# A change to a kernel

A Trainium2 kernel in Tile for eight cores. Each change is traced through the code before it is run; then its result is given, and at the end why.

## The reference

~~~python
import math
import jax, jax.numpy as jnp
from jax import lax
import numpy as np
D_MODEL = 1024
BATCH = 1
SEQ = 2048
DEPTH = 1
MIX_WIDTH = D_MODEL
ATT_WIDTH = MIX_WIDTH // 2
POOL_WIDTH = MIX_WIDTH - ATT_WIDTH
HEAD_DIM = 64
N_Q_HEADS = ATT_WIDTH // HEAD_DIM
N_KV_HEADS = 2
Q_PER_KV = N_Q_HEADS // N_KV_HEADS
KV_WIDTH = N_KV_HEADS * HEAD_DIM
Q_BLOCK = 128
GRID_W = 64
AXIS_ROPE_DIM = HEAD_DIM // 2
ROPE_THETA = 10000.0
POOL_WINDOWS = (2, 4, 8, 16)
N_POOL_GROUPS = len(POOL_WINDOWS)
POOL_GROUP_DIM = POOL_WIDTH // N_POOL_GROUPS
IN_PROJ_WIDTH = ATT_WIDTH + 2 * KV_WIDTH + POOL_WIDTH
D_FF = 2816
CONV_W = 3
N_MOD = 6
EPS = 1e-6
kernel_name = "hybrid_gqa_pool_convffn_adaln_block"
def rmsnorm(x, g):
    xf = x.astype(jnp.float32)
    y = xf * lax.rsqrt(jnp.mean(xf * xf, axis=-1, keepdims=True) + EPS)
    return (y * g.astype(jnp.float32)).astype(x.dtype)
def axial_rope_tables(T):
    rows = T // GRID_W
    row = jnp.repeat(jnp.arange(rows), GRID_W).astype(jnp.float32)
    col = jnp.tile(jnp.arange(GRID_W), rows).astype(jnp.float32)
    inv = 1.0 / (ROPE_THETA ** (jnp.arange(0, AXIS_ROPE_DIM, 2, dtype=jnp.float32) / AXIS_ROPE_DIM))
    ang_r = row[:, None] * inv[None, :]
    ang_c = col[:, None] * inv[None, :]
    return jnp.cos(ang_r), jnp.sin(ang_r), jnp.cos(ang_c), jnp.sin(ang_c)
def rotate_chunk(u, cos, sin):
    half = AXIS_ROPE_DIM // 2
    u1, u2 = u[..., :half], u[..., half:]
    cos = cos[None, :, None, :]
    sin = sin[None, :, None, :]
    return jnp.concatenate([u1 * cos - u2 * sin, u2 * cos + u1 * sin], axis=-1)
def apply_axial_rope(u, tables):
    cr, sr, cc, sc = tables
    uf = u.astype(jnp.float32)
    out = jnp.concatenate([rotate_chunk(uf[..., :AXIS_ROPE_DIM], cr, sr),
                           rotate_chunk(uf[..., AXIS_ROPE_DIM:], cc, sc)], axis=-1)
    return out.astype(u.dtype)
def blocked_gqa(q, k, v):
    B, T = q.shape[0], q.shape[1]
    nb = T // Q_BLOCK
    q = q * jnp.asarray(1.0 / math.sqrt(HEAD_DIM), q.dtype)
    qb = q.reshape(B, nb, Q_BLOCK, N_KV_HEADS, Q_PER_KV, HEAD_DIM).transpose(1, 0, 2, 3, 4, 5)
    def one_block(qblk):
        s = jnp.einsum('bqkgd,bskd->bkgqs', qblk, k).astype(jnp.float32)
        p = jax.nn.softmax(s, axis=-1).astype(v.dtype)
        return jnp.einsum('bkgqs,bskd->bqkgd', p, v)
    o = lax.map(one_block, qb)
    return o.transpose(1, 0, 2, 3, 4, 5).reshape(B, T, N_Q_HEADS * HEAD_DIM)
def centred_mean_minus_self(u, w):
    B, T, C = u.shape
    uf = u.astype(jnp.float32)
    S = jnp.concatenate([jnp.zeros((B, 1, C), jnp.float32), jnp.cumsum(uf, axis=1)], axis=1)
    t = jnp.arange(T)
    lo = jnp.maximum(t - w // 2, 0)
    hi = jnp.minimum(t + w // 2 - 1, T - 1)
    win = S[:, hi + 1] - S[:, lo]
    cnt = (hi - lo + 1).astype(jnp.float32)[None, :, None]
    return (win / cnt - uf).astype(u.dtype)
def pool_mixer(u, w_pool, pool_scale):
    B, T, _ = u.shape
    ug = u.reshape(B, T, N_POOL_GROUPS, POOL_GROUP_DIM)
    pooled = jnp.stack([centred_mean_minus_self(ug[:, :, g], POOL_WINDOWS[g])
                        for g in range(N_POOL_GROUPS)], axis=2)
    mixed = jnp.einsum('btgc,gcd->btgd', pooled, w_pool)
    return mixed.reshape(B, T, POOL_WIDTH) * pool_scale
def conv_gated_ffn(h, w_up, conv_w, conv_b, w_down):
    u = h @ w_up
    up = jnp.pad(u, ((0, 0), (1, 1), (0, 0)))
    u = up[:, :-2] * conv_w[0] + up[:, 1:-1] * conv_w[1] + up[:, 2:] * conv_w[2] + conv_b
    gate, val = u[..., :D_FF], u[..., D_FF:]
    return (jax.nn.silu(gate) * val) @ w_down
def setup_float32(seed: int = 0) -> dict:
    key = jax.random.key(0)
    ks = jax.random.split(key, 16)
    f32 = jnp.float32
    nrm = lambda k, shape, s: jax.random.normal(k, shape, f32) * s
    return {
        "x": nrm(ks[0], (BATCH, SEQ, D_MODEL), 1.0),
        "c": nrm(ks[1], (BATCH, D_MODEL), 1.0),
        "w_ada": nrm(ks[2], (DEPTH, D_MODEL, N_MOD * D_MODEL), 0.5 * D_MODEL ** -0.5),
        "b_ada": nrm(ks[3], (DEPTH, N_MOD * D_MODEL), 0.01),
        "norm1_g": 1.0 + nrm(ks[4], (DEPTH, D_MODEL), 0.02),
        "w_in": nrm(ks[5], (DEPTH, D_MODEL, IN_PROJ_WIDTH), D_MODEL ** -0.5),
        "q_norm_g": 1.0 + nrm(ks[6], (DEPTH, HEAD_DIM), 0.02),
        "k_norm_g": 1.0 + nrm(ks[7], (DEPTH, HEAD_DIM), 0.02),
        "w_pool": nrm(ks[8], (DEPTH, N_POOL_GROUPS, POOL_GROUP_DIM, POOL_GROUP_DIM), POOL_GROUP_DIM ** -0.5),
        "pool_scale": 1.0 + nrm(ks[9], (DEPTH, POOL_WIDTH), 0.1),
        "w_out": nrm(ks[10], (DEPTH, MIX_WIDTH, D_MODEL), MIX_WIDTH ** -0.5),
        "norm2_g": 1.0 + nrm(ks[11], (DEPTH, D_MODEL), 0.02),
        "w_up": nrm(ks[12], (DEPTH, D_MODEL, 2 * D_FF), D_MODEL ** -0.5),
        "conv_w": nrm(ks[13], (DEPTH, CONV_W, 2 * D_FF), CONV_W ** -0.5),
        "conv_b": nrm(ks[14], (DEPTH, 2 * D_FF), 0.01),
        "w_down": nrm(ks[15], (DEPTH, D_FF, D_MODEL), D_FF ** -0.5),
    }
def reference_float32(x, c, w_ada, b_ada, norm1_g, w_in, q_norm_g, k_norm_g, w_pool, pool_scale,
              w_out, norm2_g, w_up, conv_w, conv_b, w_down):
    B, T, D = x.shape
    tables = axial_rope_tables(T)
    c_act = jax.nn.silu(c)
    for l in range(DEPTH):
        mod = c_act @ w_ada[l] + b_ada[l]
        sh1, sc1, g1, sh2, sc2, g2 = [m[:, None, :] for m in jnp.split(mod, N_MOD, axis=-1)]
        h = rmsnorm(x, norm1_g[l]) * (1.0 + sc1) + sh1
        proj = h @ w_in[l]
        o0 = ATT_WIDTH
        o1 = o0 + KV_WIDTH
        o2 = o1 + KV_WIDTH
        q = proj[..., :o0].reshape(B, T, N_Q_HEADS, HEAD_DIM)
        k = proj[..., o0:o1].reshape(B, T, N_KV_HEADS, HEAD_DIM)
        v = proj[..., o1:o2].reshape(B, T, N_KV_HEADS, HEAD_DIM)
        u_pool = proj[..., o2:]
        q = apply_axial_rope(rmsnorm(q, q_norm_g[l]), tables)
        k = apply_axial_rope(rmsnorm(k, k_norm_g[l]), tables)
        att = blocked_gqa(q, k, v)
        pool = pool_mixer(u_pool, w_pool[l], pool_scale[l])
        mix = jnp.concatenate([att, pool], axis=-1) @ w_out[l]
        x = x + g1 * mix
        h2 = rmsnorm(x, norm2_g[l]) * (1.0 + sc2) + sh2
        x = x + g2 * conv_gated_ffn(h2, w_up[l], conv_w[l], conv_b[l], w_down[l])
    return x
_drawn_inputs = setup_float32
def setup_float32(seed=0):
    import zlib
    import numpy as np
    out = dict(_drawn_inputs(seed))
    spreads = {}
    factors = {'b_ada': 5.252,
     'norm1_g': 8.0,
     'q_norm_g': 8.0,
     'k_norm_g': 8.0,
     'pool_scale': 2.97,
     'norm2_g': 8.0,
     'conv_b': 34.441}
    for name, (base, spread) in spreads.items():
        noise = np.random.default_rng([zlib.crc32(name.encode()), seed]).standard_normal(out[name].shape)
        drawn = base * np.exp(spread * noise) if base else spread * noise
        out[name] = __import__('jax').numpy.asarray(drawn.astype(out[name].dtype))
    for name, factor in factors.items():
        out[name] = (out[name] * factor).astype(out[name].dtype)
    return out
def setup_inputs():
    return {k: jnp.asarray(v).astype(jnp.bfloat16) for k, v in setup_float32(0).items()}
def reference(**inputs):
    out = reference_float32(**{k: v.astype(jnp.float32) for k, v in inputs.items()})
    return jax.tree.map(lambda v: v.astype(jnp.bfloat16), out)
~~~

## The kernel

This version passes the check below. Parts that the changes do not touch are left out, as marked.

~~~python
import numpy as np
import concourse.bass as bass
from concourse import mybir
from concourse.libnrt import PhysicalAddress, get_dma_mask_from_physical, logical_to_physical_core_id
F32 = mybir.dt.float32
BF = mybir.dt.bfloat16
FH = mybir.dt.float16
ACT = mybir.ActivationFunctionType
ALU = mybir.AluOpType
AX = mybir.AxisListType
NC = 8
T = 2048
D = 1024
TL = T // NC
KC = D // 128
DFF = 2816
MF = DFF // 128
EPS = 1e-6
GRP = [list(range(NC))]
WINS = (2, 4, 8, 16)
MA = 16
WARM = 18
MSC = 128.0
MSC2 = float(np.array([MSC, MSC], np.float16).view(np.float32)[0])
def input_shard_spec():
    sh = ("core_a", "core_b", "hbm")
    return {"c": (None, sh), "w_ada": (None, sh, None)}
ORDER = list(range(0, 64)) + list(range(192, 256)) + list(range(64, 192))
# ... lines 29 to 57 left out
def kernel(tc, ins, outs):
# ... lines 59 to 65 left out
    def after(inst, prev):
        tc.add_manual_dep(inst.ins, prev.ins.name, sync_dep, reason="order of loads")
        return inst
    with (
        tc.sbuf_pool(name="c", bufs=1) as cp,
        tc.sbuf_pool(name="xw", bufs=1, reuse_waits="tile") as xp,
        tc.sbuf_pool(name="uw", bufs=1, reuse_waits="tile") as up_,
    ):
        pid = nc.sync.partition_id()
# ... lines 75 to 79 left out
        ep = ep_cm.__enter__()
        def banks(tag, n, bufs):
            return lambda name=tag, dt=F32: pp.tile([128, n * (512 if dt == F32 else 1024)], dt, name=name, tag=tag, bufs=bufs)
        psA, psB, psV, psT = banks("a", 2, 2), banks("b", 1, 2), banks("v", 1, 1), banks("t", 1, 1)
        mk = ep.tile([128, TL], FH, name="mk")
        mva = ep.tile([128, 2, 2, 65], BF, name="mva")
        KA = xp.tile([128, NC, 2, TL], FH, name="KA", offset=32768)
        VA = ep.tile([128, NC, 260], BF, name="VA")
        qA = [ep.tile([128, 4, 2, 128], FH, name=f"qA{t}") for t in range(2)]
        zt = [ep.tile([128, 128], FH, name=f"z{i}") for i in range(2)]
        hx = cp.tile([128, 10, 16], BF, name="hx")
        mhalf = cp.tile([128, 8], F32, name="mhalf")
        def constants():
            nc.vector.memset(mhalf[:], -0.5)
            nc.vector.memset(mva[:], 1.0)
            for t in range(2):
                nc.vector.memset(qA[t][64:128, :, 0, :], 0.0)
                nc.vector.memset(qA[t][0:64, :, 1, :], 0.0)
                nc.vector.memset(zt[t][:], 0.0)
                nc.vector.memset(hx[:, 9 * t, :], 0.0)
        x = ins["x"]
        one = cp.tile([128, 1], F32, name="one")
        nc.vector.memset(one[:], 1.0)
        warm = cp.tile([128, 1], F32, name="warm")
        nc.scalar.activation(warm[:], one[:], ACT.Exp)
        constants()
        c_sb = cp.tile([128, 1], BF, name="c_sb")
        nc.sync.dma_start(out=c_sb[:], in_=ins["c"][:, :].rearrange("o p -> p o"))
        wa = xp.tile([128, 6 * D], BF, name="wa", offset=0)
        nc.sync.dma_start(out=wa[:, 0 : 2 * D], in_=ins["w_ada"][0, :, 0 : 2 * D])
        xt = [cp.tile([128, D], BF, name=f"xt{i}") for i in range(2)]
        xh = cp.tile([16, D], BF, name="xh")
        tab = cp.tile([128, 384], F32, name="tab")
        base = nc.sync.snap(pid * TL)
        nc.sync.dma_start(out=xt[0][0:64, :], in_=x[0, bass.ds(base, 64), :])
        nc.sync.dma_start(out=xt[0][64:128, :], in_=x[0, bass.ds(base + 192, 64), :])
        nc.sync.dma_start(out=xt[1][:, :], in_=x[0, bass.ds(base + 64, 128), :])
        nc.scalar.dma_start(out=tab[:], in_=tab_d[bass.ds(nc.scalar.snap(pid_a * 128), 128), :])
        hl = nc.scalar.snap((pid_a * TL + (T - 8)) % T)
# ... lines 119 to 123 left out
        r1 = cp.tile([68, 128], BF, name="r1")
        r2 = cp.tile([128, 128], BF, name="r2")
        r3 = cp.tile([48, 128], BF, name="r3")
        gqk = cp.tile([128, 2, 64], BF, name="gqk")
        cwr = ins["conv_w"][0].flatten().rearrange("(a b) -> a b", b=128)
        rows = lambda a: a.rearrange("(a b) -> a b", b=128)
        nc.gpsimd.dma_start(out=r1[0:48, :], in_=rows(ins["b_ada"][0, :]))
        nc.gpsimd.dma_start(out=r1[48:56, :], in_=rows(ins["norm1_g"][0, :]))
        nc.gpsimd.dma_start(out=r1[56:64, :], in_=rows(ins["norm2_g"][0, :]))
        nc.gpsimd.dma_start(out=r1[64:68, :], in_=rows(ins["pool_scale"][0, :]))
        nc.gpsimd.dma_start(out=gqk[:, 1, :], in_=ins["k_norm_g"][0:1, :].to_broadcast([128, 64]))
        nc.gpsimd.dma_start(out=gqk[:, 0, :], in_=ins["q_norm_g"][0:1, :].to_broadcast([128, 64]))
        wi = xp.tile([128, KC, 1280], BF, name="wi", offset=12288)
        wiv = ins["w_in"][0].rearrange("(k p) n -> p k n", p=128)
        nc.sync.dma_start(out=wi[:, :, 512:768], in_=wiv[:, :, 512:768])
        ce = cp.tile([128, 1], F32, name="ce")
        nc.scalar.activation(ce[:], c_sb[:], ACT.Exp, scale=-1.0)
        nc.vector.tensor_scalar(ce[:], ce[:], 1e38, 1.0, ALU.min, ALU.add)
        cr = cp.tile([128, 1], F32, name="cr")
        nc.vector.reciprocal(cr[:], ce[:])
        ca = cp.tile([128, 1], FH, name="ca")
# ... lines 145 to 147 left out
        idh = cp.tile([128, 128], FH, name="idh")
        nc.vector.tensor_copy(idh[:], idf)
        idb = cp.tile([128, 128], BF, name="idb")
        nc.vector.tensor_copy(idb[:], idf)
        sel = cp.tile([8, 8, 128], FH, name="sel")
        nc.gpsimd.tensor_copy(sel[:], idf[0:8, 0:8].unsqueeze(2).to_broadcast([8, 8, 128]))
        mods = cp.tile([128, 48], F32, name="mods")
        ptl = cp.tile([128, 48], F32, name="ptl")
        pta = [cp.tile([128, NC, 16], F32, name="pta0"), cp.tile([128, NC, 32], F32, name="pta1")]
        def ada_mm(i):
            lo, hi = ((0, 16), (16, 48))[i]
            ps = psV("ada")
            for t in range(lo, hi):
                nc.tensor.matmul(ps[:, t : t + 1], lhsT=wa[:, t * 128 : (t + 1) * 128], rhs=ca[:], start=True, stop=True)
            (nc.vector.tensor_copy if i == 0 else nc.scalar.copy)(ptl[:, lo:hi], ps[:, lo:hi])
        def ada_ag(i):
            lo, hi = ((0, 16), (16, 48))[i]
            with tc.collective(replica_groups=GRP, shared_outs=[pta[i][:]], sems=1) as cc:
                inc = cc.remote_dma_broadcast_einops(pta[i][:], ptl[:, lo:hi], remote_sem=cc.sems[0], repeat="R p f -> S p R f")
                trig = cc.last_trigger
                cc.wait_inc(cc.sems[0], inc, acquire=[pta[i][:]])
            return trig
        def ada_sum(i):
            lo, hi = ((0, 16), (16, 48))[i]
            nc.vector.tensor_reduce(mods[:, lo:hi], pta[i][:].rearrange("p r t -> p t r"), AX.X, ALU.add)
            nc.vector.tensor_add(mods[:, lo:hi], mods[:, lo:hi], cols[:, lo:hi])
        cols = cp.tile([128, 68], F32, name="cols")
        cwc = cp.tile([128, 176], F32, name="cwc")
        pst = psT("rt", BF)
        nc.tensor.transpose(pst[:, 0:68], r1[:, :], idb[0:68, 0:68])
        nc.vector.tensor_copy(cols[:], pst[:, 0:68])
        ada_mm(0)
        wps = psA("warm")
        for i in range(WARM):
            nc.tensor.matmul(wps[:, 0:256], lhsT=wa[:, 0:128], rhs=wa[:, 0:256], start=True, stop=True)
        trig = ada_ag(0)
        ada_sum(0)
        for o in (0, 256):
            after(nc.sync.dma_start(out=wi[:, :, o : o + 256], in_=wiv[:, :, o : o + 256]), trig)
        after(nc.sync.dma_start(out=wa[:, 2 * D : 6 * D], in_=ins["w_ada"][0, :, 2 * D : 6 * D]), trig)
        for o in (768, 1024):
            after(nc.sync.dma_start(out=wi[:, :, o : o + 256], in_=wiv[:, :, o : o + 256]), trig)
        band = up_.tile([128, 2, 4, TL], FH, name="band", offset=57344)
        bandh = up_.tile([16, 4, TL], FH, name="bandh", offset=61440)
        after(nc.sync.dma_start(out=band[:], in_=band_d[bass.ds(nc.sync.snap(pid * 128), 128), :].rearrange("p (t g q) -> p t g q", t=2, g=4)), trig)
        after(nc.sync.dma_start(out=bandh[:], in_=bandh_d[bass.ds(nc.sync.snap(pid * 16), 16), :].rearrange("p (g q) -> p g q", g=4)), trig)
        wpl = cp.tile([128, 4, 128], BF, name="wpl")
        after(nc.sync.dma_start(out=wpl[:], in_=ins["w_pool"][0].rearrange("g c d -> c g d")), trig)
        n1, n2 = cols[:, 48:56], cols[:, 56:64]
        psc, cvb = cols[:, 64:68], cwc[:, 132:176]
        a1 = cp.tile([128, 8], F32, name="a1")
        nc.vector.scalar_tensor_tensor(a1[:], mods[:, 8:16], 1.0, n1, ALU.add, ALU.mult)
        b1 = mods[:, 0:8]
        if True:
            def rstd_of(ms, name, w=1, parts=128):
                r = ep.tile([128, w], F32, name=name)
                nc.vector.tensor_scalar(r[0:parts], ms, EPS, None, ALU.add)
                nc.gpsimd.tensor_tensor(r[0:parts], r[0:parts], mhalf[0:parts, 0:w], ALU.pow)
                return r
            hT = up_.tile([128, KC, 272], FH, name="hT", offset=49152)
            psx = [psB(f"xT{i}", FH)[:].rearrange("p (k c) -> p k c", k=4) for i in range(2)]
            psh = psV("xTh", FH)
            xn0 = None
            for i, (xx, p) in enumerate(((xt[0], 128), (xt[1], 128), (xh, 16))):
                ms = ep.tile([128, 1], F32, name=f"ms{i}")
                sq = ep.tile([128, D], BF, name="sq", bufs=1, tag="sq")
                nc.scalar.activation(sq[0:p], xx[0:p, :], ACT.Square, scale=1.0 / 32, accum_out=ms[0:p])
                r = rstd_of(ms[0:p], f"n1_{i}", 1, p)
                xn = ep.tile([128, D], FH, name="xn", bufs=2 if i < 2 else 1, tag="xn" if i < 2 else "xnh")
                nc.vector.tensor_scalar(xn[0:p], xx[0:p, :], r[0:p], None, ALU.mult)
                xn0 = xn if i == 0 else xn0
                for k in range(KC):
                    o = psx[k // 4][:, k % 4, i * 128 : (i + 1) * 128] if i < 2 else psh[:, k * 128 : k * 128 + p]
                    nc.tensor.transpose(o, xn[0:p, k * 128 : (k + 1) * 128], idh[0:p, 0:p])
            hraw = ep.tile([128, KC, 16], F32, name="hraw")
            nc.vector.tensor_copy(hraw[:], psh[:].rearrange("p (k c) -> p k c", k=KC)[:, :, 0:16])
            wps = psA("warm")
            for i in range(12):
                nc.tensor.matmul(wps[:, 0:256], lhsT=idh[:], rhs=xn0[:, 0:256], start=True, stop=True)
            rg = cp.tile([128, 2, 2, 2, 64], F32, name="rg")
            gf = cp.tile([128, 2, 64], F32, name="gf")
            nc.gpsimd.tensor_copy(gf[:, 1, :], gqk[:, 1, :])
            nc.gpsimd.tensor_scalar(gf[:, 0, :], gqk[:, 0, :], 0.125, 0.0, ALU.mult, ALU.add)
            for z in (1, 0):
                for t in range(2):
                    nc.gpsimd.tensor_mul(rg[:, t, z, 0, :], rope[:, t, 0:64], gf[:, z, :])
                    sv = rope[:, t, 64:128].rearrange("p (a b i) -> p a b i", a=2, b=2)
                    gv = gf[:, z, :].rearrange("p (a b i) -> p a b i", a=2, b=2)
                    ov = rg[:, t, z, 1, :].rearrange("p (a b i) -> p a b i", a=2, b=2)
                    for b in range(2):
                        nc.gpsimd.tensor_mul(ov[:, :, b, :], sv[:, :, b, :], gv[:, :, 1 - b, :])
            def rope_of(ps, nh, t, z, t1, t2, eng=nc.vector):
                pv = ps.rearrange("p (h d) -> p h d", d=64)
# ... lines 241 to 251 left out
            def mean_sq(ps, nh, name):
                sq = ep.tile([128, 512], F32, name="rsq", bufs=1, tag="rsq")
                nc.scalar.activation(sq[:, 0 : nh * 64], ps, ACT.Square, scale=0.125)
                ss = ep.tile([128, nh], F32, name=name)
                nc.vector.tensor_reduce(ss[:], sq[:, 0 : nh * 64].rearrange("p (h d) -> p h d", d=64), AX.X, ALU.add)
                return rstd_of(ss[:], name + "r", nh)
            qp = [ep.tile([128, 512], FH, name=f"qp{t}") for t in range(2)]
            kr = ep.tile([128, 2, 128], FH, name="kr")
            kt1 = ep.tile([128, 2, 128], F32, name="kt1")
            kt2 = ep.tile([128, 2, 128], F32, name="kt2")
            ksq = ep.tile([128, 2, 128], F32, name="ksq")
            kss = ep.tile([128, 4], F32, name="kss")
            def q_mm(t, ps, ks):
                for k in ks:
                    nc.tensor.matmul(ps, lhsT=hT[:, k, t * 128 : (t + 1) * 128], rhs=wi[:, k, 0:512], start=k == 0, stop=k == KC - 1)
            def q_rope(t, ps):
                r = mean_sq(ps, 8, f"q{t}")
                t1 = ep.tile([128, 512], F32, name="rt1", bufs=1, tag="rt1")
                t2 = ep.tile([128, 512], F32, name="rt2", bufs=1, tag="rt2")
                rope_of(ps, 8, t, 0, t1[:], t2[:])
                nc.vector.tensor_mul(
                    qp[t][:].rearrange("p (j g d) -> p j g d", g=2, d=64), t1[:].rearrange("p (g j d) -> p j g d", g=2, d=64),
                    r[:].rearrange("p (g j) -> p j g", g=2).unsqueeze(3).to_broadcast([128, 4, 2, 64]),
                )
            def q_rope_pool(t, ps):
                q = ep.tile([128, 512], F32, name="q_sb")
                nc.scalar.copy(q[:], ps)
                r = mean_sq(q[:], 8, f"q{t}")
                t1 = ep.tile([128, 512], F32, name="rt1", bufs=1, tag="rt1")
                t2 = ep.tile([128, 512], F32, name="rt2", bufs=1, tag="rt2")
                rope_of(q[:], 8, t, 0, t1[:], t2[:], nc.gpsimd)
                nc.gpsimd.tensor_mul(
                    qp[t][:].rearrange("p (j g d) -> p j g d", g=2, d=64), t1[:].rearrange("p (g j d) -> p j g d", g=2, d=64),
                    r[:].rearrange("p (g j) -> p j g", g=2).unsqueeze(3).to_broadcast([128, 4, 2, 64]),
                )
            def q_T(t):
                pt = psT("qT", FH)
                for j in range(4):
                    nc.tensor.transpose(pt[:, j * 128 : (j + 1) * 128], qp[t][:, j * 128 : (j + 1) * 128], idh[:])
                ptv = pt[:, 0:512].rearrange("p (j c) -> p j c", j=4)
                nc.vector.tensor_copy(qA[t][0:64, :, 0, :], ptv[0:64])
                nc.vector.tensor_copy(qA[t][64:128, :, 1, :], ptv[64:128])
            ut = [up_.tile([128, 512], FH, name=f"ut{i}", offset=53504 + i * 1024) for i in range(3)]
            pooled = up_.tile([128, 4, TL], BF, name="pooled", offset=63488)
            cat = ep.tile([128, 2, KC, 128], BF, name="cat")
            catT = [cat[:, t] for t in range(2)]
            def pool_in(t, ps, ks):
                p, c0 = (128, t * 128) if t < 2 else (16, 256)
                for k in ks:
                    nc.tensor.matmul(ps[0:p, 0:512], lhsT=hT[:, k, c0 : c0 + p], rhs=wi[:, k, 768:1280], start=k == 0, stop=k == KC - 1)
                if ks[-1] == KC - 1:
                    nc.scalar.copy(ut[t][0:p, :], ps[0:p, 0:512])
            def pool_sums(h):
                ps = (psV, psT)[h]("sums", F32)
                for i in range(2):
                    g = 2 * h + i
                    for t in range(3):
                        p = 128 if t < 2 else 16
                        rhs = band[:, t, g, :] if t < 2 else bandh[:, g, :]
                        nc.tensor.matmul(ps[:, i * 256 : (i + 1) * 256], lhsT=ut[t][0:p, g * 128 : (g + 1) * 128], rhs=rhs, start=t == 0, stop=t == 2)
                nc.scalar.copy(pooled[:, 2 * h : 2 * h + 2, :], ps[:].rearrange("p (g q) -> p g q", g=2))
            def pool_mix(h):
                ps = (psV, psT)[h]("pmix", F32)
                for i in range(2):
                    g = 2 * h + i
                    nc.tensor.matmul(ps[:, i * 256 : (i + 1) * 256], lhsT=wpl[:, g, :], rhs=pooled[:, g, :], start=True, stop=True)
                for i in range(2):
                    g = 2 * h + i
                    nc.scalar.mul(cat[:, :, 4 + g, :], ps[:, i * 256 : (i + 1) * 256].rearrange("p (t q) -> p t q", t=2), psc[:, g : g + 1])
            ht = ep.tile([128, KC, 16], F32, name="ht")
            def halo_h():
                nc.vector.tensor_mul(ht[:], hraw[:], a1[:].unsqueeze(2).to_broadcast([128, KC, 16]))
                nc.vector.tensor_add(hT[:, :, 256:272], ht[:], b1.unsqueeze(2).to_broadcast([128, KC, 16]))
            ORDERED = {mybir.EngineType.PE, mybir.EngineType.Activation, mybir.EngineType.DVE}
# ... lines 326 to 331 left out
            for i, k in enumerate((0, 4, 1, 5, 2, 6, 3, 7)):
                for t in range(2):
                    nc.tensor.matmul(kvp[t][:, 0:256], lhsT=hT[:, k, t * 128 : (t + 1) * 128], rhs=wi[:, k, 512:768], start=i == 0, stop=i == KC - 1)
            q0 = psA("q0")[:, 0:512]
            q1 = psA("q1")[:, 0:512]
            q_mm(0, q0, range(8))
            halo_h()
# ... lines 339 to 352 left out
            for t in range(2):
                nc.tensor.transpose(pt[:, t * 128 : (t + 1) * 128], kr[:, t, :], idh[:])
            nc.scalar.copy(mk[:], pt[:, 0:256])
            cc_cm = tc.collective(replica_groups=GRP, shared_outs=[KA[:], VA[:], pta[1][:]], sems=3)
# ... lines 357 to 365 left out
            q_rope_pool(1, q1)
            u0, u1 = psB("u0"), psB("u1")
            pool_in(0, u0, range(5))
            q_T(0)
# ... lines 370 to 373 left out
            cc.wait_inc(cc.sems[2], i3, acquire=[pta[1][:]])
            cc_cm.__exit__(None, None, None)
            chain = [trig] * 3
            def load(o, i):
                d = after(nc.sync.dma_start(out=o, in_=i), chain[-3])
                chain.append(d)
            att = [ep.tile([128, 8, 64], BF, name=f"att{t}") for t in range(2)]
            units = [(t, j) for t in range(2) for j in range(4)]
            mxs = {}
            def scores(c):
                u, ch = divmod(c, 4)
                t, j = units[u]
                if ch == 0:
                    mxs[u] = ep.tile([128, 4, 2], F32, name="mx", bufs=2, tag="mx")
                ps = psA("s")[:].rearrange("p (g n) -> p g n", g=2)
                for g in range(2):
                    p = slice(64 * g, 64 * g + 64)
                    nc.tensor.matmul(ps[:, 1 - g, :], lhsT=qA[t][p, j, g, :], rhs=KA[p, 2 * ch : 2 * ch + 2, g, :], start=True, stop=True)
                nc.vector.tensor_reduce(mxs[u][:, ch, :], ps, AX.X, ALU.max)
            def row_max(u):
                m2 = ep.tile([128, 2], F32, name="m2", bufs=2, tag="m2")
                nc.vector.tensor_reduce(m2[:], mxs[u][:].rearrange("p c g -> p g c"), AX.X, ALU.max)
                nc.vector.tensor_scalar(zt[u % 2][:].rearrange("p (a b) -> p a b", a=2)[:, :, 0], m2[:], -1.0 / MSC, None, ALU.mult)
            def max_rows(u):
                t, j = units[u]
                pz = psT("zT", FH)
                nc.tensor.transpose(pz[:, 0:128], zt[u % 2][:], idh[:])
                nc.scalar.copy(qA[t][64:128, j, 0, :], pz[64:128, 0:128])
                nc.scalar.copy(qA[t][0:64, j, 1, :], pz[0:64, 0:128])
            def probs(u, kp):
                t, j = units[u]
                st = psB("st")
                for i in range(4):
                    kk, g = i // 2, i % 2
                    nc.tensor.matmul(
                        st[:, i * 128 : (i + 1) * 128], lhsT=KA[:, kp, g, kk * 128 : (kk + 1) * 128], rhs=qA[t][:, j, g, :],
                        start=True, stop=True,
                    )
                pe = ep.tile([128, 512], BF, name="pe", tag="pe", bufs=5)
                nc.scalar.activation(pe[:], st[:], ACT.Exp)
                return pe
            def values(kp, pe, pv):
                for i in range(4):
                    kk, g = i // 2, i % 2
                    nc.tensor.matmul(
                        pv[:, g * 65 : g * 65 + 65], lhsT=pe[:, i * 128 : (i + 1) * 128],
                        rhs=VA[:, kp, kk * 130 + g * 65 : kk * 130 + g * 65 + 65],
                        start=kp == 0 and i == 0, stop=kp == 7 and i >= 2, skip_group_check=True,
                    )
            def normalise(u, pv):
                t, j = units[u]
                pvv = pv[:, 0:130].rearrange("p (g d) -> p g d", g=2)
                rs = ep.tile([128, 2], F32, name="rs", bufs=2, tag="rs")
                nc.vector.reciprocal(rs[:], pvv[:, :, 64])
                nc.vector.tensor_mul(
                    att[t][:].rearrange("p (g j) d -> p g j d", g=2)[:, :, j, :], pvv[:, :, 0:64],
                    rs[:].unsqueeze(2).to_broadcast([128, 2, 64]),
                )
            def conv_cols():
                pc = psT("ct", BF)
                nc.tensor.transpose(pc[:, 0:128], r2[:, :], idb[:])
                nc.tensor.transpose(pc[:, 128:176], r3[:, :], idb[0:48, 0:48])
                nc.scalar.copy(cwc[:], pc[:, 0:176])
            a2 = ep.tile([128, 8], F32, name="a2")
            b2 = mods[:, 24:32]
            gb = [ep.tile([128, D], FH, name="g1bc"), cp.tile([128, D], FH, name="g2bc")]
            g1b, g2b = gb
            gc = [ep.tile([128, 8], FH, name=f"gc{i}") for i in range(2)]
            gr = ep.tile([8, 2, 128], FH, name="gr")
            def gates():
                nc.vector.scalar_tensor_tensor(a2[:], mods[:, 32:40], 1.0, n2, ALU.add, ALU.mult)
                for i, o in ((0, 16), (1, 40)):
                    nc.vector.tensor_copy(gc[i][:], mods[:, o : o + 8])
            def gates_T():
                pg = psT("gT", FH)
                for i in range(2):
                    nc.tensor.transpose(pg[0:8, i * 128 : (i + 1) * 128], gc[i][:], idh[:])
                nc.scalar.copy(gr[:], pg[0:8, 0:256].rearrange("p (i c) -> p i c", i=2))
            def gate_bc(i, n):
                ps = psT("gbc", F32)
                for k in range(4):
                    nc.tensor.matmul(ps[:, k * 128 : (k + 1) * 128], lhsT=sel[:, n * 4 + k, :], rhs=gr[:, i, :], start=True, stop=True)
                nc.scalar.copy(gb[i][:, n * 512 : (n + 1) * 512], ps[:])
            x1 = [cp.tile([128, D], FH, name=f"x1_{t}") for t in range(2)]
            h2T = cp.tile([128, KC, 258], BF, name="h2T")
            hm = ep.tile([128, 16], BF, name="hm")
            def att_cols(t, ks):
                af = att[t][:].rearrange("p h d -> p (h d)")
                pt = psT("attT", BF)
                for i, k in enumerate(ks):
                    nc.tensor.transpose(pt[:, i * 128 : (i + 1) * 128], af[:, k * 128 : (k + 1) * 128], idb[:])
                nc.scalar.copy(catT[t][:, ks[0] : ks[-1] + 1 : ks[1] - ks[0], :], pt[:, 0 : len(ks) * 128].rearrange("p (k c) -> p k c", c=128))
            def mix_part(t, n, ps, ks, last):
                for k in ks:
                    nc.tensor.matmul(ps, lhsT=catT[t][:, k, :], rhs=wo[:, k, n * 512 : (n + 1) * 512], start=False, stop=last and k == ks[-1])
            def fold_gate():
                for k in (4, 5, 6, 7, 0, 1, 2, 3):
                    nc.gpsimd.tensor_mul(wo[:, k, :], wo[:, k, :], g1b[:])
            def mix_x(t, n, ps):
                nc.tensor.matmul(ps, lhsT=idb[:], rhs=xt[t][:, n * 512 : (n + 1) * 512], start=True, stop=False)
            def squares(t, n, ps):
                if n == 0:
                    n2r[t] = ep.tile([128, 2], F32, name=f"s2_{t}")
                sq = ep.tile([128, 512], BF, name="sq2", bufs=2, tag="sq2")
                nc.scalar.activation(sq[:], ps, ACT.Square, scale=1.0 / 32, accum_out=n2r[t][:, n : n + 1])
            def copy_x1(t, n, ps):
                (nc.scalar.copy if t and n else nc.vector.tensor_copy)(x1[t][:, n * 512 : (n + 1) * 512], ps)
            n2r = {}
            dgs = {}
            def norm2_rstd(t):
                ss = n2r[t]
                s1 = ep.tile([128, 1], F32, name=f"s3_{t}")
                nc.vector.tensor_add(s1[:], ss[:, 0:1], ss[:, 1:2])
                r = rstd_of(s1[:], f"n2_{t}")
                dgs[t] = ep.tile([128, 128], FH, name=f"dg{t}")
                nc.vector.tensor_scalar(dgs[t][:], idh[:], r[:], None, ALU.mult)
            def norm2_T(t, h, ps):
                for i in range(4):
                    k = 4 * h + i
                    nc.tensor.matmul(ps[:, i * 128 : (i + 1) * 128], lhsT=x1[t][:, k * 128 : (k + 1) * 128], rhs=dgs[t][:], start=True, stop=True)
                n2r[t, h] = ps
            def norm2_out(t, ks):
                for k in ks:
                    s = n2r[t, k // 4][:, k % 4 * 128 : k % 4 * 128 + 128]
                    if t == 0:
                        o = h2T[:, k, 1:257].rearrange("p (a b) -> p a b", b=64)[:, 0:4:3, :]
                        nc.vector.tensor_scalar(o, s.rearrange("p (a b) -> p a b", b=64), a2[:, k : k + 1], b2[:, k : k + 1], ALU.mult, ALU.add)
                    elif k >= 4:
                        nc.scalar.activation(h2T[:, k, 65:193], s, ACT.Identity, scale=a2[:, k : k + 1], bias=b2[:, k : k + 1])
                    else:
                        nc.vector.tensor_scalar(h2T[:, k, 65:193], s, a2[:, k : k + 1], b2[:, k : k + 1], ALU.mult, ALU.add)
            def halo():
                nc.vector.tensor_copy(hm[:, 0:8], h2T[:, :, 1])
                nc.vector.tensor_copy(hm[:, 8:16], h2T[:, :, 256])
                with tc.collective(replica_groups=GRP, shared_outs=[hx[:]], sems=1) as cc:
                    inc = cc.remote_dma_broadcast_einops(hx[:, 1:9, :], hm[:], remote_sem=cc.sems[0], repeat="R p f -> S p R f")
                    cc.wait_inc(cc.sems[0], inc, acquire=[hx[:]])
            def halo_in():
                nc.vector.tensor_copy(h2T[:, :, 0], hx[:, bass.ds(pid_v, 1), 8:16].rearrange("p o k -> p (o k)"))
                nc.vector.tensor_copy(h2T[:, :, 257], hx[:, bass.ds(pid_v + 2, 1), 0:8].rearrange("p o k -> p (o k)"))
            mix = {}
            plan = {}
            def at(slot, f, *args):
                plan.setdefault(slot, []).append((f, args))
            def mix_start(t, n):
                if t == 0:
                    mix[t, n] = psT("mix", F32)[:]
                else:
                    mix[t, n] = psA("mix")[:, 0:512]
            at(14, q_T, 1)
            at(1, ada_sum, 1)
            at(2, gates)
            at(3, gates_T)
            for i in range(4):
                at(4 + i, gate_bc, i // 2, i % 2)
            at(7, fold_gate)
            at(30, conv_cols)
            at(35, att_cols, 0, (0, 1, 2, 3))
            for n in range(2):
                at(38 + 8 * n, mix_start, 0, n)
                at(38 + 8 * n, lambda n: mix_x(0, n, mix[0, n]), n)
                for i, ks in enumerate(((4, 5), (6, 7), (0, 1), (2, 3))):
                    at(38 + 8 * n + i, lambda n, ks, i: mix_part(0, n, mix[0, n], ks, i == 3), n, ks, i)
                at(42 + 8 * n, lambda n: squares(0, n, mix[0, n]), n)
                at(42 + 8 * n, lambda n: copy_x1(0, n, mix[0, n]), n)
            at(51, att_cols, 1, (0, 2))
            at(52, norm2_rstd, 0)
            for h in range(2):
                at(54 + 2 * h, lambda h: norm2_T(0, h, psT("h2T")), h)
                for i in range(2):
                    at(54 + 2 * h + i, norm2_out, 0, (4 * h + 2 * i, 4 * h + 2 * i + 1))
            at(58, halo)
            for n in range(2):
                at(52 + n, mix_start, 1, n)
                at(52 + n, lambda n: mix_x(1, n, mix[1, n]), n)
                for i, ks in enumerate(((4, 5), (6, 7), (0, 2))):
                    at(54 + 2 * i + n, lambda n, ks: mix_part(1, n, mix[1, n], ks, False), n, ks)
            if True:
                scores(0)
                u2 = psA("u2")
                pool_in(2, u2, range(4))
                scores(1)
                pool_in(2, u2, range(4, 8))
                scores(2)
                pool_sums(0)
                scores(3)
                pool_sums(1)
                load(r2[:, :], cwr[0:128, :])
                load(r3[0:4, :], cwr[128:132, :])
                load(r3[4:48, :], rows(ins["conv_b"][0, :]))
                wo = cp.tile([128, KC, D], BF, name="wo")
                wov = ins["w_out"][0].rearrange("(k p) n -> p k n", p=128)
                for k in range(0, KC, 2):
                    load(wo[:, k : k + 2, :], wov[:, k : k + 2, :])
                wuv = ins["w_up"][0].rearrange("(k p) (z n) -> p k z n", p=128, z=2)
                wua = [up_.tile([128, KC, 2, 256], BF, name=f"wua{i}", offset=i * 8192) for i in range(MA // 2)]
# ... lines 570 to 572 left out
                wdv = ins["w_down"][0].rearrange("(k p) n -> p k n", p=128)
                wd0 = xp.tile([128, 16, D], BF, name="wd0", offset=0)
                for k in range(0, 16, 4):
                    load(wd0[:, k : k + 4, :], wdv[:, k : k + 4, :])
                row_max(0)
                scores(4)
                pool_mix(0)
                max_rows(0)
                scores(5)
                pool_mix(1)
                pes, pvs = {}, {}
                def pv_step(s2):
                    u2, kp2 = divmod(s2, 8)
                    if kp2 == 0:
                        pvs[u2] = psV("pv")
                    values(kp2, pes.pop(s2), pvs[u2])
                for s in range(67):
                    u, kp = divmod(s, 8)
                    if s >= 10 and kp == 2:
                        normalise(u - 1, pvs.pop(u - 1))
                    if kp % 2 == 0 and s + 12 < 64:
                        scores(s // 2 + 6)
                    if kp == 3 and u + 1 < 8:
                        row_max(u + 1)
                    if kp == 5 and u + 1 < 8:
                        max_rows(u + 1)
                    if s < 64:
                        pes[s] = probs(u, kp)
                    if kp == 3:
                        pv_step(s - 3)
                    if 2 <= s < 66 and kp != 2:
                        pv_step(s - 2)
                    for f, args in plan.get(s, ()):
                        f(*args)
                att_cols(1, (1, 3))
                for n in range(2):
                    mix_part(1, n, mix[1, n], (1, 3), True)
                wps = psB("warm")
                for i in range(5):
                    nc.tensor.matmul(wps[:], lhsT=idb[:], rhs=xt[1][:, 0:512], start=True, stop=True)
                squares(1, 0, mix[1, 0])
                copy_x1(1, 0, mix[1, 0])
                squares(1, 1, mix[1, 1])
                copy_x1(1, 1, mix[1, 1])
                halo_in()
                norm2_rstd(1)
                for h in range(2):
                    norm2_T(1, h, (psT, psV)[h]("h2T"))
                norm2_out(1, range(KC))
                ms_cm.__exit__(None, None, None)
        ep_cm.__exit__(None, None, None)
        pp_cm.__exit__(None, None, None)
        with tc.sbuf_pool(name="late", bufs=1, reuse_waits="tile") as lp, tc.psum_pool(name="ps2", bufs=1, reuse_waits="tile") as p2:
            wub = lp.tile([128, KC, 2, (MF - MA) * 128], BF, name="wub")
            for z in range(2):
                nc.sync.dma_start(out=wub[:, :, z, :], in_=wuv[:, :, z, MA * 128 :])
            wd1 = xp.tile([128, 6, D], BF, name="wd1", offset=32768)
            nc.sync.dma_start(out=wd1[:], in_=wdv[:, 16:22, :])
            wds = [wd0[:, k, :] for k in range(16)] + [wd1[:, k, :] for k in range(6)]
            ends = lambda a: a.rearrange("p (a b) -> p a b", b=64)[:, 0:4:3, :]
            aT = lp.tile([128, MF, TL], BF, name="aT")
            for m in range(MF):
                pss = [p2.tile([128, 512], F32, name="u", tag="u", bufs=8) for _ in range(2)]
                res = []
                for z, f in enumerate((m, MF + m)):
                    ps = pss[z]
                    for k in (0, 4, 1, 5, 2, 6, 3, 7):
                        w = wua[m // 2][:, k, z, m % 2 * 128 : m % 2 * 128 + 128] if m < MA else wub[:, k, z, (m - MA) * 128 : (m - MA + 1) * 128]
                        nc.tensor.matmul(ps[:, 0:258], lhsT=w, rhs=h2T[:, k, :], start=k == 0, stop=k == 7)
                    t0 = lp.tile([128, TL], F32, name="t0", tag="t0", bufs=2)
                    cw = lambda i: cwc[:, i * 44 + f : i * 44 + f + 1]
                    nc.scalar.activation(t0[:], ps[:, 1:257], ACT.Identity, scale=cw(1), bias=cvb[:, f : f + 1])
                    nc.vector.scalar_tensor_tensor(t0[:], ps[:, 0:256], cw(0), t0[:], ALU.mult, ALU.add)
                    t2 = lp.tile([128, TL], F32 if z == 0 else BF, name="t2", tag=f"t2{z}", bufs=3)
                    nc.vector.scalar_tensor_tensor(t2[:], ps[:, 2:258], cw(2), t0[:], ALU.mult, ALU.add)
                    res.append(t2)
                sg = lp.tile([128, TL], BF, name="sg", tag="sg", bufs=3)
                nc.scalar.activation(sg[:], res[0][:], ACT.Silu)
                nc.gpsimd.tensor_mul(aT[:, m, 0:128].rearrange("p (a b) -> p a b", b=64), ends(sg[:]), ends(res[1][:]))
                nc.gpsimd.tensor_mul(aT[:, m, 128:256], sg[:, 64:192], res[1][:, 64:192])
            pieces = [(0, 0, 512), (0, 512, 512), (1, 0, 512), (1, 512, 256), (1, 768, 256)]
            evs = [up_.tile([128, NC, w], BF, name=f"ev{i}", offset=i * 8192) for i, (t, c0, w) in enumerate(pieces)]
            ov = out[0].rearrange("(r s) d -> s r d", s=TL)
            with tc.collective(replica_groups=GRP, shared_outs=[e[:] for e in evs], sems=len(pieces)) as cc:
                for i, (t, c0, w) in enumerate(pieces):
                    ps = p2.tile([128, 512], F32, name="dn", tag="u", bufs=8)
                    for k in range(MF):
                        nc.tensor.matmul(ps[:, 0:w], lhsT=aT[:, k, t * 128 : (t + 1) * 128], rhs=wds[k][:, c0 : c0 + w], start=k == 0, stop=k == MF - 1)
                    sl = slice(c0, c0 + w)
                    to = lp.tile([128, 512], F32, name="to", bufs=2, tag="to")
                    nc.vector.tensor_mul(to[:, 0:w], ps[:, 0:w], g2b[:, sl])
                    ob = lp.tile([128, w], BF, name=f"ob{i}")
                    nc.vector.tensor_add(ob[:], to[:, 0:w], x1[t][:, sl])
                    ev = evs[i]
                    for arm in tc.SwitchCoreId([mybir.EngineType.Pool, mybir.EngineType.SP], n=128):
# ... lines 668 to 675 left out
                        else:
# ... lines 677 to 683 left out
                            for p0, p1, s0 in sp:
                                nc.sync.dma_start(out=ov[s0 : s0 + p1 - p0, 0, sl], in_=ob[p0:p1, :])
                                nc.sync.dma_start(out=ov[s0 : s0 + p1 - p0, 1:NC, sl], in_=ev[p0:p1, 1:NC, :])
~~~

## The check

Each version is built for the chip and then run in the instruction-level simulator with its race detector on. The run must end, and the outputs must be finite and agree with the reference within bounds. A version can fail by a data race, a semaphore race, a deadlock, NaN or inf, wrong values, a read of memory that it has not written, or a refusal by the build. The simulator fills memory that was never written with NaN and refuses most reads of bytes that still belong to an earlier tile. Tile gives a tile its slot at its first write; tiles of one tag take their slots in the order in which the code first writes them, while other ready work may be reordered; a deadlock over slots is found when the kernel is built.

## Change 1, to the kernel above

~~~diff
--- before.py
+++ after.py
@@ -409,7 +409,7 @@
                         st[:, i * 128 : (i + 1) * 128], lhsT=KA[:, kp, g, kk * 128 : (kk + 1) * 128], rhs=qA[t][:, j, g, :],
                         start=True, stop=True,
                     )
-                pe = ep.tile([128, 512], BF, name="pe", tag="pe", bufs=5)
+                pe = ep.tile([128, 512], BF, name="pe", tag="pe", bufs=7)
                 nc.scalar.activation(pe[:], st[:], ACT.Exp)
                 return pe
             def values(kp, pe, pv):
@@ -465,10 +465,11 @@
                 nc.scalar.copy(catT[t][:, ks[0] : ks[-1] + 1 : ks[1] - ks[0], :], pt[:, 0 : len(ks) * 128].rearrange("p (k c) -> p k c", c=128))
             def mix_part(t, n, ps, ks, last):
                 for k in ks:
-                    nc.tensor.matmul(ps, lhsT=catT[t][:, k, :], rhs=wo[:, k, n * 512 : (n + 1) * 512], start=False, stop=last and k == ks[-1])
-            def fold_gate():
+                    nc.tensor.matmul(ps, lhsT=catT[t][:, k, :], rhs=wo[:, k, n * 512 : (n + 1) * 512], start=t == 0 and k == 4, stop=last and k == ks[-1])
+            def fold_gate(n):
                 for k in (4, 5, 6, 7, 0, 1, 2, 3):
-                    nc.gpsimd.tensor_mul(wo[:, k, :], wo[:, k, :], g1b[:])
+                    w = wo[:, k, n * 512 : (n + 1) * 512]
+                    nc.gpsimd.tensor_mul(w, w, g1b[:, n * 512 : (n + 1) * 512])
             def mix_x(t, n, ps):
                 nc.tensor.matmul(ps, lhsT=idb[:], rhs=xt[t][:, n * 512 : (n + 1) * 512], start=True, stop=False)
             def squares(t, n, ps):
@@ -476,15 +477,20 @@
                     n2r[t] = ep.tile([128, 2], F32, name=f"s2_{t}")
                 sq = ep.tile([128, 512], BF, name="sq2", bufs=2, tag="sq2")
                 nc.scalar.activation(sq[:], ps, ACT.Square, scale=1.0 / 32, accum_out=n2r[t][:, n : n + 1])
+            def add_x(n, ps):
+                sl = slice(n * 512, (n + 1) * 512)
+                nc.vector.tensor_add(x1[0][:, sl], ps, xt[0][:, sl])
             def copy_x1(t, n, ps):
                 (nc.scalar.copy if t and n else nc.vector.tensor_copy)(x1[t][:, n * 512 : (n + 1) * 512], ps)
             n2r = {}
             dgs = {}
-            def norm2_rstd(t):
+            def norm2_rstd(t, between=None):
                 ss = n2r[t]
                 s1 = ep.tile([128, 1], F32, name=f"s3_{t}")
                 nc.vector.tensor_add(s1[:], ss[:, 0:1], ss[:, 1:2])
                 r = rstd_of(s1[:], f"n2_{t}")
+                if between:
+                    between()
                 dgs[t] = ep.tile([128, 128], FH, name=f"dg{t}")
                 nc.vector.tensor_scalar(dgs[t][:], idh[:], r[:], None, ALU.mult)
             def norm2_T(t, h, ps):
@@ -521,21 +527,21 @@
                 else:
                     mix[t, n] = psA("mix")[:, 0:512]
             at(14, q_T, 1)
-            at(1, ada_sum, 1)
-            at(2, gates)
+            at(0, ada_sum, 1)
+            at(1, gates)
             at(3, gates_T)
-            for i in range(4):
-                at(4 + i, gate_bc, i // 2, i % 2)
-            at(7, fold_gate)
+            for n in range(2):
+                at(8 + 2 * n, gate_bc, 0, n)
+                at(8 + 2 * n, fold_gate, n)
+                at(18 + 2 * n, gate_bc, 1, n)
             at(30, conv_cols)
             at(35, att_cols, 0, (0, 1, 2, 3))
             for n in range(2):
                 at(38 + 8 * n, mix_start, 0, n)
-                at(38 + 8 * n, lambda n: mix_x(0, n, mix[0, n]), n)
                 for i, ks in enumerate(((4, 5), (6, 7), (0, 1), (2, 3))):
                     at(38 + 8 * n + i, lambda n, ks, i: mix_part(0, n, mix[0, n], ks, i == 3), n, ks, i)
-                at(42 + 8 * n, lambda n: squares(0, n, mix[0, n]), n)
-                at(42 + 8 * n, lambda n: copy_x1(0, n, mix[0, n]), n)
+                at(42 + 8 * n, lambda n: add_x(n, mix[0, n]), n)
+                at(43 + 8 * n, lambda n: squares(0, n, x1[0][:, n * 512 : (n + 1) * 512]), n)
             at(51, att_cols, 1, (0, 2))
             at(52, norm2_rstd, 0)
             for h in range(2):
@@ -550,14 +556,13 @@
                     at(54 + 2 * i + n, lambda n, ks: mix_part(1, n, mix[1, n], ks, False), n, ks)
             if True:
                 scores(0)
-                u2 = psA("u2")
+                scores(1)
+                u2 = psB("u2")
                 pool_in(2, u2, range(4))
-                scores(1)
+                scores(2)
                 pool_in(2, u2, range(4, 8))
-                scores(2)
+                scores(3)
                 pool_sums(0)
-                scores(3)
-                pool_sums(1)
                 load(r2[:, :], cwr[0:128, :])
                 load(r3[0:4, :], cwr[128:132, :])
                 load(r3[4:48, :], rows(ins["conv_b"][0, :]))
@@ -576,9 +581,10 @@
                     load(wd0[:, k : k + 4, :], wdv[:, k : k + 4, :])
                 row_max(0)
                 scores(4)
-                pool_mix(0)
+                pool_sums(1)
                 max_rows(0)
                 scores(5)
+                pool_mix(0)
                 pool_mix(1)
                 pes, pvs = {}, {}
                 def pv_step(s2):
@@ -586,7 +592,7 @@
                     if kp2 == 0:
                         pvs[u2] = psV("pv")
                     values(kp2, pes.pop(s2), pvs[u2])
-                for s in range(67):
+                for s in range(66):
                     u, kp = divmod(s, 8)
                     if s >= 10 and kp == 2:
                         normalise(u - 1, pvs.pop(u - 1))
@@ -594,28 +600,29 @@
                         scores(s // 2 + 6)
                     if kp == 3 and u + 1 < 8:
                         row_max(u + 1)
-                    if kp == 5 and u + 1 < 8:
+                    if kp == 6 and u + 1 < 8:
                         max_rows(u + 1)
                     if s < 64:
                         pes[s] = probs(u, kp)
-                    if kp == 3:
+                    if kp == 4 and s < 64:
+                        pv_step(s - 4)
                         pv_step(s - 3)
-                    if 2 <= s < 66 and kp != 2:
+                    if 2 <= s < 66 and kp not in (2, 3):
                         pv_step(s - 2)
                     for f, args in plan.get(s, ()):
                         f(*args)
+                normalise(7, pvs.pop(7))
                 att_cols(1, (1, 3))
                 for n in range(2):
                     mix_part(1, n, mix[1, n], (1, 3), True)
                 wps = psB("warm")
-                for i in range(5):
+                for i in range(9):
                     nc.tensor.matmul(wps[:], lhsT=idb[:], rhs=xt[1][:, 0:512], start=True, stop=True)
                 squares(1, 0, mix[1, 0])
                 copy_x1(1, 0, mix[1, 0])
                 squares(1, 1, mix[1, 1])
                 copy_x1(1, 1, mix[1, 1])
-                halo_in()
-                norm2_rstd(1)
+                norm2_rstd(1, halo_in)
                 for h in range(2):
                     norm2_T(1, h, (psT, psV)[h]("h2T"))
                 norm2_out(1, range(KC))
@@ -631,6 +638,8 @@
             wds = [wd0[:, k, :] for k in range(16)] + [wd1[:, k, :] for k in range(6)]
             ends = lambda a: a.rearrange("p (a b) -> p a b", b=64)[:, 0:4:3, :]
             aT = lp.tile([128, MF, TL], BF, name="aT")
+            for _ in range(2):
+                p2.tile([128, 512], F32, name="skip", tag="u", bufs=8)
             for m in range(MF):
                 pss = [p2.tile([128, 512], F32, name="u", tag="u", bufs=8) for _ in range(2)]
                 res = []
~~~

### Trace

1. Hunks in order.
 - `pe` bufs 5 → 7: tag "pe", pool `ep`, +2048 bytes per partition.
 - `mix_part`: `start=t == 0 and k == 4`; touches the "t" and "a" PSUM tags.
 - `fold_gate(n)`: half columns of `wo` and `g1b`, on GpSimd.
 - `add_x`: PSUM plus `xt[0]` into `x1[0]`, on VectorE.
 - `norm2_rstd(t, between)`: a callback between the rstd and `dgs`.
 - Plan: `ada_sum` 1→0, `gates` 2→1, `gate_bc`/`fold_gate` at 8, 10 and `gate_bc(1)` at 18, 20; `mix_x(0)` gone, `add_x` at 42+8n, `squares` at 43+8n.
 - Prologue: `u2` from psA to psB, `pool_sums(1)` and `pool_mix(0)` later.
 - Loop: 66 trips, `max_rows` at kp 6, `pv_step` regrouped, `normalise(7)` after the loop.
 - Tail: 9 warm matmuls, `halo_in` as callback.
 - Late: two `skip` tiles of tag "u" that nothing writes.

2. Does every `pv_step` still run once and in order? s=2 and s=3 run none. s=4 runs 0, 1, 2; s=5 runs 3; s=9 runs 7. In the middle, s=34 and 35 run none, s=36 runs 32, 33, 34. At the end s=63 runs 61, s=64 runs 62, s=65 runs 63. The `kp == 4 and s < 64` branch cannot reach past the probabilities. All 64 are covered, and step 8u precedes the others of its unit, so `start=kp == 0 and i == 0` still opens each bank.

3. Do the "pe" slots suffice? At s=36 `probs` has made 36 before 32 is consumed, so 32 to 36 are live: five, with seven slots. ScalarE cannot wait on a `values` that stands behind it for a slot.

4. Does psV (one slot) hold? `normalise(0)` runs at s=10, after step 7 at s=9; the next "pv" tile is first written at s=12. `normalise(7)` now follows the loop, where `pvs` still holds 7, and it precedes `att_cols(1, (1, 3))`, which needs j=2, 3. No plan entry lies above slot 59, so dropping s=66 loses only that normalise, which has been moved.

5. Is `max_rows` at kp 6 in time? `row_max(u+1)` is at kp 3 and its last scores, `4u+7`, at kp 2. `probs(u+1, 0)` comes at the next kp 0 and reads the rows written at kp 6. Closed.

6. psT has one slot and several users; is a tile read after a later one is written? `max_rows` falls at 6, 14, 22, 30, 38, 46, 54, always ahead of that slot's plan. `mix[0,0]` lives from 38 (after zT) through `add_x` at 42; `mix[0,1]` from 46 to 50. `att_cols` at 51, zT at 54, then h2T at 54–55 and 56–57. Slots 8, 10, 18, 20 hold only `gate_bc`. `q_T(1)` at 14 comes after zT and before `scores(16)` at s=20. No interleaving appears.

7. The accumulation without `mix_x`: for t=0, `ks` begins (4, 5), so k=4 has start and clears the bank; 5, 6, 7, 0, 1, 2, 3 add; stop falls at k=3. The Trainium skill's PSUM page asks the group's first matmul to reset the bits, which this does. For t=1 `mix_x` still has `start=True`. The residual enters through `nc.vector.tensor_add(x1[0][:, sl], ps, xt[0][:, sl])`: one PSUM input and one SBUF input, legal by the same page, which allows VectorE at most one PSUM tensor.

8. `squares(0, n, x1[0][...])` at 43 and 51 reads what `add_x` wrote at 42 and 50. It makes `n2r[0]` at n=0, and `norm2_rstd(0)` follows at 52. The squares now use the fp16 value of x1, which is also the value normalised; a rounding change only.

9. Gates: `ada_sum(1)` at 0 is after `cc.wait_inc(... acquire=[pta[1][:]])`; `gates` at 1 reads its sums; `gates_T` at 3; `gate_bc(0, n)` writes half n of `g1b` just before `fold_gate(n)` reads it. Both halves of all eight k are multiplied once before `mix_part` at 38. `g2b` is ready at 20. GpSimd sees only SBUF here.

10. The prologue: `u2` of psB is one bank, and `ps[0:16, 0:512]` fits it. u0 and u1 occupy both "b" slots; their last parts are in lines left out, ahead of this point. `copy` into `ut[2]` comes with the second `pool_in`, before `pool_sums(0)`. The psA tag then carries only scores until 52, where scores have ended (`s + 12 < 64`, last at 50), so the two `mix` tiles take both slots.

11. `pool_sums(1)` now stands after the weight loads. `wua[7]` covers 57344–65536 of `up_`, the bytes of `band`, `bandh` and `pooled`; `wua[6]` covers `ut`. Could the load land first? `band`, `ut` and `pooled` were all first written earlier and are released only after every accessor, `pool_sums(1)` and `pool_mix` included; the overlapping load has to wait for those releases. Could that wait be circular? `pool_sums(1)` needs only `ut`, bands and psT, none from these loads, and `wo` and r2/r3 are issued ahead. The exact load lines are partly left out. psT then runs sums → zT → pmix, each copied out at once.

12. `norm2_rstd(1, halo_in)`: columns 0 and 257 of `h2T` are still written before the FFN, and `hx` is acquired by the halo collective at 58. `halo_in` is disjoint from `dgs`. The callback only fills the wait on GpSimd's pow. The slot-52 call passes no callback.

13. Space: growth is 2048 bytes. Printed `cp` tiles come to about 44.8 KB, `xp` ends at 45056, `up_` at 65536, and printed `ep` tiles to about 52.5 KB with `pe` at 7168; about 208 KB against about 212,800 bytes. The margin is under 5 KiB, but padding and the tiles of lines left out prevent a full total. A small risk stays.

14. The `skip` tiles: no write, hence no slot under the first-write rule. Even if they held two of eight banks, six remain for pairs of "u" and single "dn" tiles. Nothing reads them. Nine warm matmuls write one psB tile with start each time, unread.

15. Weighing: no schedule found leads to a fault. The riskiest new access is `pool_sums(1)` reading `band` and `ut` after the overlapping loads in the code; the release of those tiles after their last reader closes it. Residual doubts are space and the unwritten tiles. The forecast is that the version should pass.

Verdict before the run: it passes the check (chance of passing: 86 in 100).

### Result

The version passed the check.

## Why change 1 passed

A near version produced NaN or inf:

~~~text
concourse.bass_interp.WorkerFailure: Worker process crashed during simulation: 1 (exit code 1), 2 (exit code 1), 3 (exit code 1), 4 (exit code 1), 5 (exit code 1), 6 (exit code 1), 7 (exit code 1), 8 (exit code 1)
Worker 1 raised bass_rust.NonfiniteError: attT_1663 has 16384 nan elements, 50%
(The other workers' errors are in this exception's `raised`, and on stderr.)
~~~

From that version to this one:

~~~diff
--- before.py
+++ after.py
@@ -612,4 +612,5 @@
                     for f, args in plan.get(s, ()):
                         f(*args)
+                normalise(7, pvs.pop(7))
                 att_cols(1, (1, 3))
                 for n in range(2):
~~~

The easiest place to break is the shorter loop. `for s in range(66)` stops at s = 65, where u = 8 and kp = 1. `if s >= 10 and kp == 2` therefore never fires for unit 7; it last fires at s = 58, for unit 6. The old loop reached s = 66 and normalised unit 7 there.

`normalise(7, pvs.pop(7))` after the loop replaces that trip. It stands after `pv_step(63)`, issued at s = 65, and before `att_cols(1, (1, 3))`, so the sums are complete and the attention columns exist before the transposes read them.

The near version lacks only this line. Unit 7 is t = 1, j = 3, so `normalise` would write heads 3 and 7 of `att[1]`; nothing else writes them. `att_cols(1, (1, 3))` transposes heads 2, 3 and 6, 7: half the columns were never written, and the simulator fills such memory with NaN. The message agrees: `attT_1663 has 16384 nan elements, 50%`, that is 2 blocks × 64 partitions × 128 columns out of 2 × 128 × 128. The rule, every byte written before its first read, comes from the check's text; which heads are missing comes from the code.

On a chip. No chip run of this version is shown, and a pass in the simulator leaves that open.

The trace in hindsight. The forecast was right. Step 4 decided it: the last trip lost only that normalise, which was moved after the loop and ahead of the `att_cols` that needs j = 3. The near run confirms it.

One sum in step 13 is false. "printed `ep` tiles to about 52.5 KB" recounts to 51,664 bytes unpadded. With 44,804, 45,056 and 65,536 the printed total is 207,060 against about 212,800, a gap of about 5,750 bytes, so "under 5 KiB" does not follow from those tiles. Padding and left-out tiles remain uncounted there.

The pass settles the doubts about space and the unwritten `skip` tiles. Step 10 (u0, u1) and step 11 (the loads) rested partly on left-out lines.

To carry over. When a software-pipelined loop loses its last trip, list every branch that only that trip took and find where each now runs, before the first reader of what it writes.
